# A change to a kernel

A Trainium2 kernel in raw Bass. Each change is traced through the code before it is run; then its result is given, and at the end why.

## The inputs

From the reference program:

~~~python
D_MODEL = 1024
BATCH = 1
SEQ = 256
DEPTH = 2
HEAD_DIM = 64
ATT_HEADS = D_MODEL // HEAD_DIM
ATT_WIDTH = ATT_HEADS * HEAD_DIM
ROT_DIM = HEAD_DIM // 4
ROPE_THETA = 500000.0
DILATED_PATTERNS = ((128, 1), (512, 4), (2048, 16))
MAX_REACH = 2048
Q_BLOCK = 128
SSM_WIDTH = D_MODEL // 2
SSM_GROUP = 16
SSM_GROUPS = SSM_WIDTH // SSM_GROUP
SSM_STATE = 64
POOL_WIDTH = 2 * D_MODEL
POOL_WINDOWS = (2, 4, 8, 16)
POOL_GROUP = POOL_WIDTH // len(POOL_WINDOWS)
EVEN_IN = 4 * ATT_WIDTH + 2 * SSM_WIDTH
EVEN_OUT = ATT_WIDTH + SSM_WIDTH
ODD_IN = 2 * POOL_WIDTH
N_EVEN = (DEPTH + 1) // 2
N_ODD = DEPTH // 2
RMS_EPS = 1e-6
RET_HEAD_DIM = 128
RET_WIDTH = D_MODEL // 2
RET_HEADS = RET_WIDTH // RET_HEAD_DIM
HGRN_HEAD_DIM = 128
HGRN_WIDTH = D_MODEL - RET_WIDTH
HGRN_HEADS = HGRN_WIDTH // HGRN_HEAD_DIM
MIX_WIDTH = RET_WIDTH + HGRN_WIDTH
IN_WIDTHS = [RET_WIDTH] * 4 + [HGRN_WIDTH] * 5
IN_COLS = sum(IN_WIDTHS)
RET_CHUNK = 128
HGRN_CHUNK = 64
ROPE_BASE = 10000.0
def setup_inputs(seed=0):
    out = dict(first_inputs(seed))
    for name, value in second_inputs(seed + 1).items():
        if name != "x":
            out[name + "_2"] = value
    return out
def setup_inputs(seed=0):
    import zlib
    import numpy as np
    out = dict(_drawn_inputs(seed))
    spreads = {}
    factors = {'ssm_a_re': 8.0,
     'ssm_glu_b': 5.917,
     'norm1_g_2': 2.822,
     'ret_norm_g_2': 6.363,
     'hgrn_norm_g_2': 6.573,
     'lower_bounds_2': 8.0,
     'norm2_g_2': 4.292,
     'final_norm_g_2': 2.832}
    for name, (base, spread) in spreads.items():
        noise = np.random.default_rng([zlib.crc32(name.encode()), seed]).standard_normal(out[name].shape)
        drawn = base * np.exp(spread * noise) if base else spread * noise
        out[name] = __import__('jax').numpy.asarray(drawn.astype(out[name].dtype))
    for name, factor in factors.items():
        out[name] = (out[name] * factor).astype(out[name].dtype)
    return out
~~~

## The kernel

This version passes the check below. Parts that the changes do not touch are left out, as marked.

~~~python
from contextlib import ExitStack
import math
import numpy as np
import concourse.bass as bass
from concourse import mybir
F32 = mybir.dt.float32
U8 = mybir.dt.uint8
ALU = mybir.AluOpType
ACT = mybir.ActivationFunctionType
X = mybir.AxisListType.X
P = 128
S = 256
D = 1024
NT = S // P
DC = D // P
HEADS, HD = 16, 64
ROT = HD // 4
SSM_W, SSM_G, SSM_H, SSM_N = 512, 32, 16, 64
SSM_TILES = SSM_G * SSM_N // P
WINDOWS = (2, 4, 8, 16)
POOL_W = 2048
RH, RD = 4, 128
LEVELS = 8
NE, CAP, FF = 16, 32, 1024
EPS = 1e-6
RING = 6
SLOT = 4096
MASKED = -1e30
ROUND = 12582912.0
TURN = 6.283185
VEC = {}
# ... lines 32 to 38 left out
NVEC = _at
CON = {}
# ... lines 41 to 45 left out
NCON = _at
# ... lines 47 to 52 left out
    mult = (d <= 128).astype(float) + ((d % 4 == 0) & (d <= 512)) + ((d % 16 == 0) & (d <= 2048))
# ... lines 54 to 86 left out
STATE_SLOT = [4 * i // 3 for i in range(SSM_TILES + 2)]
HEAD_STEPS = {8: (0, 1, 2, 3, 4), 9: (4, 6, 8, 10, 11), 10: (11, 13, 15, 17, 18)}
class Chain:
    def __init__(self, eng, sem):
        self.eng, self.sem, self.n = eng, sem, 0
    def go(self, ins):
        self.n += 1
        ins.then_inc(self.sem, 1)
    def settle(self):
        self.eng.wait_ge(self.sem, self.n)
    def link(self, ins):
        self.go(ins)
        self.settle()
def build(nc, a, out, upto=99):
    with ExitStack() as ctx:
        def sb(name, shape, dt=F32):
            return ctx.enter_context(nc.sbuf_tensor(name, shape, dt))
        def sem(name):
            return ctx.enter_context(nc.semaphore(name))
        ring = sb("ring", [P, RING, SLOT])
        x = sb("x", [P, NT, D])
        xs = sb("xs", [P, NT, D])
        xT = sb("xT", [P, DC, S])
        row = sb("row", [P, D])
        vec = sb("vec", [P, NVEC])
        con = sb("con", [P, NCON])
        ssq = sb("ssq", [P, NT])
        std = sb("std", [P, NT])
        rstd = sb("rstd", [P, NT])
        WORK = 17920
        work = sb("work", [P, WORK])
        DP = [ctx.enter_context(nc.psum_tensor(f"dense{i}", [P, 2, 512], F32)) for i in range(2)]
        WB = [ctx.enter_context(nc.psum_tensor(f"bank{i}", [P, 512], F32)) for i in range(4)]
        def vc(name, c=None):
            lo, hi = VEC[name]
            return vec[:, lo:hi] if c is None else vec[:, lo + c:lo + c + 1]
        def cn(name):
            lo, hi = CON[name]
            return con[:, lo:hi]
        ident = cn("ident")
        def area(at, pattern, **sizes):
            n = 1
            for v in sizes.values():
                n *= v
            assert at + n <= WORK, (at, n)
            return work[:, at:at + n].rearrange(pattern, **sizes)
# ... lines 133 to 163 left out
        erec = area(15936, "p (h i) -> p h i", h=HEADS, i=NT)
        att = xs
        u_tok = area(0, "p (i n) -> p i n", i=NT, n=POOL_W)
        gT = area(4096, "p (c s) -> p c s", c=16, s=S)
        mixT = area(8192, "p (c s) -> p c s", c=16, s=S)
        poolm = area(12288, "p (w n) -> p w n", w=4, n=3 * P)
        rq_tok = area(0, "p (i n) -> p i n", i=NT, n=512)
        rk_tok = area(1024, "p (i n) -> p i n", i=NT, n=512)
        rv_tok = area(2048, "p (i n) -> p i n", i=NT, n=512)
        v2_tok = area(3072, "p (i n) -> p i n", i=NT, n=512)
        rgT = area(4096, "p (h s) -> p h s", h=RH, s=S)
        hgT = area(5120, "p (h s) -> p h s", h=RH, s=S)
        Q2_AT, K2_AT = 6144, 8192
# ... lines 177 to 181 left out
        DEC_AT = [13312, 15360, 16384, 16896, 17152, 17280, 17344]
# ... lines 183 to 214 left out
        units = []
        def by_columns(w, rows, lo, n):
            return w[0:rows, lo:lo + n].rearrange("(k p) n -> p k n", p=P), rows // P, n
        def by_rows(w, k0, nk):
            return w[k0 * P:(k0 + nk) * P, :].rearrange("(k p) n -> p k n", p=P), nk, w.shape[1]
        wi = a["even_w_in"][0]
# ... lines 221 to 230 left out
        FIRST2, OUT2, MOE = [], [], []
        for l in range(2):
            FIRST2.append(len(units))
            for lo in (3584, 2048, 2560, 3072, 0, 512, 1024, 1536, 4096):
                units.append(by_columns(a["w_in_2"][l], D, lo, 512))
            OUT2.append(len(units))
            for k in range(2):
                units.append(by_rows(a["w_out_2"][l], 4 * k, 4))
            MOE.append(len(units))
            units += [None] * (6 * NE)
        landed = [sem(f"landed{i}") for i in range(RING)]
        unit_done = sem("unit_done")
        def slot_of(u):
            _, k, n = units[u]
            return ring[:, u % RING, 0:k * n].rearrange("p (k n) -> p k n", k=k)
        small_in = sem("small_in")
        x_in = sem("x_in")
        bmat_in = sem("bmat_in")
        cmat_in = sem("cmat_in")
        pool_in = sem("pool_in")
        row_in = sem("row_in")
# ... lines 252 to 258 left out
        xT_ready = sem("xT_ready")
        dense_out = sem("dense_out")
        eps_set = sem("eps_set")
        gated = sem("gated")
# ... lines 263 to 334 left out
        mix_sb = sem("mix_sb")
        def halves(t, half, right):
            return t.rearrange("p (m r n) -> p m r n", r=2, n=half)[:, :, int(right), :]
        block = ctx.enter_context(nc.Block())
        @block.sync
        def _(sp):
            sp.dma_start(x[:], a["x"][0].rearrange("(i p) n -> p i n", p=P)).then_inc(x_in, 16)
            sp.dma_start(vec[:], a["vectors"]).then_inc(small_in, 16)
            sp.dma_start(con[:], a["constants"]).then_inc(small_in, 16)
            sp.wait_ge(x_in, 16)
            def load(u):
                src, k, n = units[u]
                if u >= RING:
                    sp.wait_ge(unit_done, u - RING + 1)
                sp.dma_start(slot_of(u), src).then_inc(landed[u % RING], 16)
            for u in range(FIRST2[0]):
                load(u)
            for l in range(2):
                for u in range(FIRST2[l], MOE[l]):
                    load(u)
                halves = [a[n][l].rearrange("e (p k) n -> e p k n", k=DC) for n in ("w_gate_2", "w_up_2")]
                down = a["w_down_2"][l].rearrange("e (q p b) n -> e p q b n", p=P, b=2)
                with sp.Fori(0, NE) as e:
                    for j in range(6):
                        s = (MOE[l] + j) % RING
                        sp.wait_ge(unit_done, e * 6 + (MOE[l] + j - RING + 1))
                        if j < 4:
                            src = halves[j % 2][bass.ds(e, 1), :, 4 * (j // 2):4 * (j // 2) + 4, :]
                            src, dst = src.rearrange("o p k n -> (o p) k n"), ring[:, s, :].rearrange("p (k n) -> p k n", k=4)
                        else:
                            src = down[bass.ds(e, 1), :, 2 * (j - 4):2 * (j - 4) + 2, :, :]
                            src = src.rearrange("o p q b n -> (o p) q (b n)")
                            dst = ring[:, s, :].rearrange("p (q n) -> p q n", q=2)
                        sp.dma_start(dst, src).then_inc(landed[s], 16)
            sp.wait_ge(final_done, NT)
            sp.dma_start(out.rearrange("(i p) n -> p i n", p=P), xs[:]).then_inc(out_sent, 16)
            sp.wait_ge(out_sent, 16)
        @block.gpsimd
        def _(gp):
# ... lines 374 to 382 left out
            for i in range(SSM_TILES):
# ... lines 384 to 389 left out
                if i >= 2:
                    gp.wait_ge(cs_ready, i - 1)
                g.tensor_tensor(frac[i % 2], turns, whole, ALU.subtract).then_inc(frac_ready, 1)
                gp.wait_ge(frac_ready, i + 1)
            for w, t in enumerate((q_tok, k_tok)):
                gp.wait_ge(dense_out, 3 + 2 * w)
                hv = t.rearrange("p i (h c) -> p i h c", c=HD)
                for i in range(NT):
# ... lines 398 to 404 left out
                    own.link(g.tensor_tensor(t4[3], x1, ss, ALU.mult))
                    g.tensor_tensor(x1, t4[0], t4[1], ALU.subtract).then_inc(rope_done, 1)
                    g.tensor_tensor(x2, t4[2], t4[3], ALU.add).then_inc(rope_done, 1)
                    gp.wait_ge(rope_done, 4 * w + 2 * i + 2)
# ... lines 409 to 414 left out
            for l in range(2):
                for w, t in enumerate((rq_tok, rk_tok)):
                    gp.wait_ge(dense_out, 26 + 11 * l + 7 + w)
                    hv = t.rearrange("p i (h c) -> p i h c", c=RD)
                    for i in range(NT):
# ... lines 420 to 426 left out
                        own.link(g.tensor_tensor(t4[3], x1, ss, ALU.mult))
                        g.tensor_tensor(x1, t4[0], t4[1], ALU.subtract).then_inc(rot_done, 1)
                        g.tensor_tensor(x2, t4[2], t4[3], ALU.add).then_inc(rot_done, 1)
                        n_rot += 2
# ... lines 431 to 446 left out
        def _(act):
# ... lines 448 to 453 left out
            def load_sqrt():
                own.link(s.activation(warm[:], eps[:], ACT.Sqrt))
            def rms(i, src):
                own.link(s.activation(xs[:, i, :], src, ACT.Square, accum_out=ssq[:, i:i + 1]))
                s.activation(std[:, i:i + 1], ssq[:, i:i + 1], ACT.Sqrt, scale=1.0 / D, bias=eps[:]).then_inc(std_ready, 1)
            def norm_between(last, k):
                load_sqrt()
                for i in range(NT):
                    if i == 0:
                        act.wait_ge(tile0_ps, k)
                    else:
                        act.wait_ge(unit_done, last + 1)
                    rms(i, DP[i][:].rearrange("p a b -> p (a b)"))
                    act.wait_ge(x_ready, 2 * (k - 1) + i + 1)
                    rms(i, x[:, i, :])
            def tok_out(u, dst, lo, scale=1.0, d=None):
                act.wait_ge(unit_done, u + 1)
                s.activation(dst[:, :, lo:lo + 512], DP[u % 2 if d is None else d][:], ACT.Copy, scale=scale).then_inc(dense_out, 1)
            def t_out(u, dst, c0, func=ACT.Copy, d=None):
                act.wait_ge(unit_done, u + 1)
                s.activation(dst[:, c0:c0 + 4, :], DP[u % 2 if d is None else d][:].rearrange("p b (c s) -> p (b c) s", c=2),
                             func).then_inc(dense_out, 1)
# ... lines 476 to 490 left out
            def sincos(i):
                act.wait_ge(frac_ready, i + 1)
                if i >= 2:
                    act.wait_ge(cs_used, i - 1)
                s.activation(cs[i % 2], frac[i % 2], ACT.Sin, scale=TURN).then_inc(cs_ready, 1)
            def exps(h):
                act.wait_ge(sc_max, 2 * h + 2)
                s.activation(esc[h % 2][:, 0:1, :], esc[h % 2][:, 0:1, :], ACT.Exp, scale=-1.0,
                             bias=nmax[:, h, 0:1], accum_out=esum[:, h, 0:1]).then_inc(sc_exp, 1)
                s.activation(esc[h % 2][:, 1:3, :], esc[h % 2][:, 1:3, :], ACT.Exp, scale=-1.0,
                             bias=nmax[:, h, 1:2], accum_out=esum[:, h, 1:2]).then_inc(sc_exp, 1)
# ... lines 502 to 516 left out
            for b in range(8):
                act.wait_ge(qk_ps, b + 1)
                dst = (qT if b < 4 else kT)[:, 2 * (b % 4):2 * (b % 4) + 2, :]
                s.activation(dst, WB[b % 4][:].rearrange("p (c s) -> p c s", c=2), ACT.Copy).then_inc(qk_sb, 1)
            t_out(7, gsT, 0, ACT.Silu)
            for h in range(HEAD_STEPS[8][-1] - 1):
                exps(h)
            act.wait_ge(unit_done, 9)
            for c in range(4):
                s.activation(sg[:, c, :], DP[0][:, c // 2, (c % 2) * S:(c % 2 + 1) * S], ACT.Sigmoid,
                             bias=vc("glu_b", c)).then_inc(dense_out, 1)
            for n in (9, 10):
                for h in range(HEAD_STEPS[n - 1][-1] - 1, min(HEAD_STEPS[n][-1] - 1, HEADS)):
                    exps(h)
                t_out(n, gaT, 4 * (n - 9), ACT.Silu)
            norm_between(13, 1)
            for g in range(4):
                tok_out(14 + g, u_tok, 512 * g)
                for b in range(2):
                    act.wait_ge(mix_ps, 2 * g + b + 1)
                    s.activation(mixT[:, 4 * g + 2 * b:4 * g + 2 * b + 2, :],
                                 WB[(2 * g + b) % 4][:].rearrange("p (c s) -> p c s", c=2), ACT.Copy).then_inc(mix_sb, 1)
            for g in range(4):
                t_out(18 + g, gT, 4 * g, ACT.Silu)
            norm_between(29, 2)
            act.wait_ge(lb_diff, 1)
            s.activation(lbt[:, 1, :], lbt[:, 0, :], ACT.Sigmoid).then_inc(lb_sig, 1)
            s.activation(lbt[:, 2, :], lbt[:, 0, :], ACT.Sigmoid, scale=-1.0).then_inc(lb_sig, 1)
            for l in range(2):
                u = FIRST2[l]
                tok_out(u, v2_tok, 0, d=0)
                t_out(u + 1, qs, 0, ACT.Silu, d=1)
                for d in range(2):
                    act.wait_ge(unit_done, u + d + 3)
                    z = DP[d][:].rearrange("p b (c s) -> p (b c) s", c=2)
                    s.activation(decays[:, 1 - d], z, ACT.Sigmoid).then_inc(dense_out, 1)
# ... lines 553 to 560 left out
                for w, t in enumerate((rqT, rkT)):
                    act.wait_ge(rt_ps, 2 * l + w + 1)
                    for b in range(2):
                        s.activation(t[:, 2 * b:2 * b + 2, :], WB[b][:].rearrange("p (c s) -> p c s", c=2),
                                     ACT.Copy).then_inc(rt_sb, 1)
                t_out(u + 7, rgT, 0, ACT.Silu, d=1)
                act.wait_ge(rp_ps, RH * (l + 1))
# ... lines 568 to 582 left out
                with act.Fori(0, NE) as e:
                    act.wait_ge(unit_done, e * 6 + (MOE[l] + 4))
                    s.activation(sgate, WB[0][:, 0:256], ACT.Silu).then_inc(sg_sb, 1)
                    act.wait_ge(gt_ps, e + ((NE + 1) * l + 2))
                    s.activation(wselT, WB[1][:, 256:512].rearrange("p (i s) -> p i s", i=NT), ACT.Copy).then_inc(gt_sb, 1)
                    act.wait_ge(ht_ps, e + (NE * l + 1))
                    s.activation(hidT, WB[2][:, 0:256].rearrange("p (b c) -> p b c", b=2), ACT.Copy).then_inc(ht_sb, 1)
                load_sqrt()
                for i in range(NT):
# ... lines 592 to 594 left out
        def _(dve):
# ... lines 596 to 600 left out
            def inverse(i):
                count["std"] += 1
                dve.wait_ge(std_ready, count["std"])
                own.link(v.reciprocal(rstd[:, i:i + 1], std[:, i:i + 1]))
            def normalise(i):
                inverse(i)
                ts(xs[:, i, :], x[:, i, :], rstd[:, i:i + 1], None, ALU.mult).then_inc(xs_ready, 1)
            def gain_out(i, name):
                for half in range(2):
                    count["xt"] += 1
                    dve.wait_ge(xt_ps, count["xt"])
                    g = vc(name)[:, 4 * half:4 * half + 4].unsqueeze(2).to_broadcast([P, 4, P])
                    tt(xT[:, 4 * half:4 * half + 4, i * P:(i + 1) * P],
                       WB[2 * i + half][:].rearrange("p (c s) -> p c s", c=4), g, ALU.mult).then_inc(xT_ready, 1)
            def norm_between(k, name):
                dve.wait_ge(row_in, 16 * k)
                for i in range(NT):
                    inverse(i)
                    stt(xs[:, i, :], DP[i][:].rearrange("p b n -> p (b n)"), rstd[:, i:i + 1], row[:], ALU.mult,
                        ALU.mult).then_inc(dense_out, 1)
                    dve.wait_ge(dense_out, {1: 14, 2: 24}[k] + i + 1)
                    tt(x[:, i, :], x[:, i, :], xs[:, i, :], ALU.add).then_inc(x_ready, 1)
                    dve.wait_ge(x_ready, 2 * (k - 1) + i + 1)
                    normalise(i)
                    gain_out(i, name)
            for i in range(NT):
                normalise(i)
            dve.wait_ge(small_in, 32)
            for i in range(NT):
                gain_out(i, "pre0")
            def sm(n):
                return small[:, n, :]
# ... lines 633 to 648 left out
            own.link(tt(sm(8), sm(8), sm(10), ALU.subtract))
            tt(sm(9), sm(0), sm(11), ALU.subtract).then_inc(tiny_v, 1)
            dve.wait_ge(tiny, 4)
            own.link(tt(sm(6), sm(4), sm(6), ALU.subtract))
# ... lines 653 to 655 left out
            def effective_c():
# ... lines 657 to 681 left out
                own.link(tt(t2, cmat[:, 1], kr, ALU.mult))
                stt(ceff[:, 1], t1, -1.0, t2, ALU.mult, ALU.subtract).then_inc(ceff_ready, 1)
                dve.wait_ge(ceff_ready, 1)
            for i in range(SSM_TILES):
# ... lines 686 to 704 left out
                if i >= 2:
                    dve.wait_ge(y_ps, i - 1)
                tt(state[i % 2][:, 0, :], mulc[:, 0, :], muls[:, 1, :], ALU.subtract).then_inc(state_ready, 1)
                tt(state[i % 2][:, 1, :], mulc[:, 1, :], muls[:, 0, :], ALU.add).then_inc(state_ready, 1)
                dve.wait_ge(state_ready, 2 * i + 2)
# ... lines 710 to 716 left out
            def spread_heads(hb):
                dve.wait_ge(pv_done, 4 * hb + 4)
                own.link(v.reciprocal(erec[:, 4 * hb:4 * hb + 4, :], esum[:, 4 * hb:4 * hb + 4, :]))
                for i in range(NT):
                    src = WB[3][:].rearrange("p (h i n) -> p i h n", h=4, i=NT)[:, i]
                    rec = erec[:, 4 * hb:4 * hb + 4, i:i + 1].to_broadcast([P, 4, HD])
                    tt(att[:, i, 256 * hb:256 * hb + 256].rearrange("p (h n) -> p h n", h=4), src, rec,
                       ALU.mult).then_inc(o_sb, 1)
# ... lines 725 to 746 left out
                    tt(gsT, gsT, sg, ALU.mult).then_inc(ssm_done, 1)
            spread_heads(3)
            for b in range(4):
                dve.wait_ge(at_ps, b + 1)
                tt(mT0[:, 2 * b:2 * b + 2, :], WB[b][:].rearrange("p (c s) -> p c s", c=2),
                   gaT[:, 2 * b:2 * b + 2, :], ALU.mult).then_inc(at_sb, 1)
            norm_between(1, "pre1")
            for g in range(4):
                dve.wait_ge(unit_done, 23 + g)
                d = DP[g % 2]
                for c in range(4):
                    ins = stt(gT[:, 4 * g + c, :], d[:, c // 2, (c % 2) * S:(c % 2 + 1) * S], vc("pscale", 4 * g + c),
                              gT[:, 4 * g + c, :], ALU.mult, ALU.mult).then_inc(gated, 1)
            norm_between(2, "n1_0")
            tt(lbt[:, 0, :], vc("lb1"), vc("lb0"), ALU.subtract).then_inc(lb_diff, 1)
            v.memset(ones[:], 1.0).then_inc(zero_set, 1)
            for l in range(2):
                u, DO = FIRST2[l], 26 + 11 * l
                dve.wait_ge(dense_out, DO + 6)
                if l == 1:
# ... lines 767 to 792 left out
                for n in range(2, LEVELS + 1):
# ... lines 794 to 796 left out
                    M = 2 * nb
# ... lines 798 to 832 left out
                for i in range(NT):
                    if i == 0:
                        dve.wait_ge(tile0_ps, 3 + l)
                    else:
                        dve.wait_ge(unit_done, MOE[l])
                    tt(x[:, i, :], x[:, i, :], DP[i][:].rearrange("p b n -> p (b n)"), ALU.add).then_inc(x_ready, 1)
                    dve.wait_ge(x_ready, 5 + 6 * l + i)
                    normalise(i)
# ... lines 841 to 867 left out
                with dve.Fori(0, NE) as e:
                    dve.wait_ge(ge_ps, e + ((NE + 1) * l + 2))
                    tt(xeT, WB[1][:, 0:256].rearrange("p (k c) -> p k c", k=DC), g2, ALU.mult).then_inc(xe_sb, 1)
                    dve.wait_ge(sg_sb, e + (NE * l + 1))
                    tt(hid.rearrange("p m b -> p (m b)"), sgate, WB[0][:, 256:512], ALU.mult).then_inc(hid_sb, 1)
                    dve.wait_ge(unit_done, e * 6 + (MOE[l] + 6))
                    v.tensor_copy(ye, WB[3][:, 0:256]).then_inc(ye_sb, 1)
                dve.wait_ge(sc_y, NE * (l + 1))
                for i in range(NT):
                    for b in range(2):
                        tt(x[:, i, 512 * b:512 * b + 512].rearrange("p (r n) -> p r n", r=2),
                           x[:, i, 512 * b:512 * b + 512].rearrange("p (r n) -> p r n", r=2),
                           DP[b][:, :, 256 * i:256 * i + 256], ALU.add).then_inc(x_ready, 1)
                dve.wait_ge(x_ready, 10 + 6 * l)
                if l == 0:
# ... lines 883 to 887 left out
            for i in range(NT):
                inverse(i)
                stt(xs[:, i, :], x[:, i, :], rstd[:, i:i + 1], row[:], ALU.mult, ALU.mult).then_inc(final_done, 1)
        @block.tensor
        def _(pe):
            mm, tr = nc.tensor.matmul, nc.tensor.transpose
            def arrived(u):
                pe.wait_ge(landed[u % RING], 16 * (u // RING + 1))
            def ahead(slots, n):
                if n < len(slots):
                    for step in slots[n]:
                        step()
            def token_unit(u, act_T, d, slots=()):
                w = slot_of(u)
                nk = units[u][1]
                arrived(u)
                for i in range(NT):
                    for k in range(nk):
                        if k % (nk // 2) == 0:
                            ahead(slots, 2 * i + k // (nk // 2))
                        last = mm(d[:, i, :], act_T[:, k, i * P:(i + 1) * P], w[:, k, :], start=k == 0, stop=k == nk - 1)
                last.then_inc(unit_done, 1)
            def t_unit(u, act_T, d, slots=()):
                w = slot_of(u)
                nk = units[u][1]
                arrived(u)
                for c in range(4):
                    ahead(slots, c)
                    for k in range(nk):
                        last = mm(d[:, c // 2, (c % 2) * S:(c % 2 + 1) * S], w[:, k, c * P:(c + 1) * P],
                                  act_T[:, k, :], start=k == 0, stop=k == nk - 1)
                last.then_inc(unit_done, 1)
            def rows_unit(u, act_T, first, last_unit):
                w = slot_of(u)
                arrived(u)
                for i in range(NT):
                    for n in range(2):
                        for k in range(4):
                            last = mm(DP[i][:, n, :], act_T[k][:, i * P:(i + 1) * P], w[:, k, 512 * n:512 * n + 512],
                                      start=first and k == 0, stop=last_unit and k == 3)
                    if i == 0 and last_unit:
                        last.then_inc(tile0_ps, 1)
                last.then_inc(unit_done, 1)
            count = {"xs": 0, "xT": 0}
            def transpose_x(i):
                count["xs"] += 1
                pe.wait_ge(xs_ready, count["xs"])
                for half in range(2):
                    for c in range(4):
                        last = tr(WB[2 * i + half][:, c * P:(c + 1) * P],
                                  xs[:, i, (4 * half + c) * P:(4 * half + c + 1) * P], ident)
                    last.then_inc(xt_ps, 1)
            def tile_in_xT():
                count["xT"] += 2
                pe.wait_ge(xT_ready, count["xT"])
            def second_tile():
                transpose_x(1)
                tile_in_xT()
# ... lines 946 to 950 left out
            def bu(i):
                c, j = i // 4, i % 4
                if i >= 2:
                    pe.wait_ge(bu_used, i - 1)
                r = slice(32 * j, 32 * j + 32)
                for f in range(2):
                    last = mm(WB[i % 2][:, f * S:(f + 1) * S], bmat[r, c, f, :], uT[r, c, :], start=True, stop=True)
                last.then_inc(bu_ps, 1)
            def cy(i):
                c, j = i // 4, i % 4
                pe.wait_ge(state_ready, 2 * i + 2)
                if i == 0:
                    pe.wait_ge(ceff_ready, 1)
                if j == 0 and c >= 2:
                    pe.wait_ge(yd_ready, c - 1)
                o = WB[2 + c % 2][32 * j:32 * j + 32, 0:S]
                mm(o, ceff[:, 0, i, :], state[i % 2][:, 0, :], start=True, stop=False)
                mm(o, ceff[:, 1, i, :], state[i % 2][:, 1, :], start=False, stop=True).then_inc(y_ps, 1)
            def state_step(n):
                if n < SSM_TILES:
                    bu(n)
                if n >= 2:
                    cy(n - 2)
            def qk_transposes(b):
                src = q_tok if b < 4 else k_tok
                if b == 0:
                    pe.wait_ge(rope_done, 8)
                    pe.wait_ge(yd_ready, 4)
                if b >= 4:
                    pe.wait_ge(qk_sb, b - 3)
                for c in range(2):
                    for i in range(NT):
                        ch = 2 * (b % 4) + c
                        last = tr(WB[b % 4][:, (2 * c + i) * P:(2 * c + i + 1) * P], src[:, i, ch * P:(ch + 1) * P], ident)
                last.then_inc(qk_ps, 1)
            def head_step(h):
                if h == 0:
                    pe.wait_ge(qk_sb, 8)
                if h < HEADS:
# ... lines 990 to 992 left out
                    mm(WB[h % 2][:, 0:P], qT[r, c, 0:P], kT[r, c, 0:P], start=True, stop=True)
                    mm(WB[h % 2][:, P:3 * P], qT[r, c, P:S], kT[r, c, :], start=True, stop=True).then_inc(sc_ps, 1)
                if 1 <= h <= HEADS:
                    g = h - 1
# ... lines 997 to 1002 left out
                if h >= 2:
# ... lines 1004 to 1011 left out
                    mm(o[:, 1, :], e[:, 1, :], vh[:, 0, :], start=True, stop=False)
                    mm(o[:, 1, :], e[:, 2, :], vh[:, 1, :], start=False, stop=True).then_inc(pv_done, 1)
            def at(step, n):
                return lambda: step(n)
            read_out = (1, 2, 3, 4, 5, 6, 7, 8, 12, 13, 14)
# ... lines 1017 to 1049 left out
            pe.wait_ge(pool_in, 16)
            for g in range(4):
                if g >= 2:
                    pe.wait_ge(dense_out, 16 + g - 1)
                if g == 1:
                    pe.wait_ge(dense_out, 16)
                token_unit(14 + g, xT, DP[g % 2], [[], [], [second_tile], []] if g == 0 else ())
                pe.wait_ge(dense_out, 16 + g + 1)
                for b in range(2):
                    n = 2 * g + b
                    if n >= 4:
                        pe.wait_ge(mix_sb, n - 3)
                    for c in range(2):
                        ch = 4 * g + 2 * b + c
                        o = WB[n % 4][:, c * S:(c + 1) * S]
                        mm(o, u_tok[:, 0, ch * P:(ch + 1) * P], poolm[:, g, 0:S], start=True, stop=False)
                        last = mm(o[:, P:S], u_tok[:, 1, ch * P:(ch + 1) * P], poolm[:, g, S:3 * P], start=False,
                                  stop=True)
                    last.then_inc(mix_ps, 1)
            for g in range(4):
                pe.wait_ge(dense_out, 16 + 4 + g - 1)
                t_unit(18 + g, xT, DP[g % 2])
            for g in range(4):
                if g < 2:
                    pe.wait_ge(dense_out, 16 + 8 - 1 + g)
                else:
                    pe.wait_ge(gated, 4 * (g - 1))
                pe.wait_ge(mix_sb, 2 * g + 2)
                t_unit(22 + g, mixT[:, 4 * g:4 * g + 4, :], DP[g % 2])
            pe.wait_ge(gated, 16)
            for n in range(4):
                rows_unit(26 + n, [gT[:, 4 * n + c, :] for c in range(4)], n == 0, n == 3)
            for l in range(2):
                u, DO = FIRST2[l], 26 + 11 * l
                transpose_x(0)
                tile_in_xT()
                if l == 1:
                    second_tile()
                def level(n):
                    pe.wait_ge(lv_ready, LEVELS * l + max(n, 1))
# ... lines 1090 to 1108 left out
                def hgrn_out():
                    pe.wait_ge(lv_sb, 18 * (l + 1))
                    for j in range(NT):
                        for h in range(RH):
                            o, c = WB[2 + j][:, h * P:(h + 1) * P], slice(h * P, (h + 1) * P)
                            mm(o, pairs[:, j, h, :], v2_tok[:, j, c], start=True, stop=False)
                            last = mm(o, cross[:, 1 - j, h, :], v2_tok[:, 1 - j, c], start=False, stop=True)
                    last.then_inc(ho_ps, 1)
                def ret_transposes(w):
                    pe.wait_ge(rot_done, 8 * (l + 1))
                    if w == 1:
                        pe.wait_ge(rt_sb, 4 * l + 2)
                    for h in range(RH):
                        for i in range(NT):
                            c = (h % 2) * S + i * P
                            last = tr(WB[h // 2][:, c:c + P], (rq_tok, rk_tok)[w][:, i, h * P:(h + 1) * P], ident)
                    last.then_inc(rt_ps, 1)
                def ret_scores(h):
                    if h == 0:
                        pe.wait_ge(rt_sb, 4 * (l + 1))
                    if h >= 2:
                        pe.wait_ge(rs_sb, RH * l + h - 1)
                    for i in range(NT):
                        last = mm(WB[h % 2][:, i * S:(i + 1) * S], rkT[:, h, i * P:(i + 1) * P], rqT[:, h, :],
                                  start=True, stop=True)
                    last.then_inc(rs_ps, 1)
                def ret_out(h):
                    if h == 0:
                        pe.wait_ge(mix_tok, 4 * l + 2)
                        pe.wait_ge(dense_out, DO + 9)
                    pe.wait_ge(rs_sb, RH * l + h + 1)
                    for j in range(NT):
                        for i in range(NT):
                            last = mm(WB[2 + j][:, h * P:(h + 1) * P], rsc[h % 2][:, i, j * P:(j + 1) * P],
                                      rv_tok[:, i, h * P:(h + 1) * P], start=i == 0, stop=i == 1)
                    last.then_inc(rp_ps, 1)
# ... lines 1145 to 1194 left out
                with pe.Fori(0, NE) as e:
                    one = e + (NE * l + 1)
                    pe.wait_ge(csel_sb, one)
                    for k in range(DC):
                        for i in range(NT):
                            last = mm(WB[1][:, k * CAP:(k + 1) * CAP], xs[:, i, k:D:DC], csel[:, i, :], start=i == 0,
                                      stop=i == 1)
                    last.then_inc(ge_ps, 1)
                    pe.wait_ge(xe_sb, one)
                    for j in range(4):
                        s = (MOE[l] + j) % RING
                        pe.wait_ge(landed[s], e * 16 + 16 * ((MOE[l] + j) // RING + 1))
                        for k in range(4):
                            for q in range(4):
                                last = mm(WB[0][32 * q:32 * q + 32, 256 * (j % 2):256 * (j % 2) + 256],
                                          xeT[:, 4 * (j // 2) + k, :],
                                          ring[:, s, k * D + 256 * q:k * D + 256 * q + 256],
                                          start=j == 0 and k == 0, stop=j >= 2 and k == 3, skip_group_check=True)
                        last.then_inc(unit_done, 1)
                    pe.wait_ge(wsel_sb, e * 2 + (2 * NE * l + 2))
                    for i in range(NT):
                        last = tr(WB[1][:, 256 + i * P:256 + (i + 1) * P], wsel[:, i].rearrange("p q c -> p (q c)"), ident)
                    last.then_inc(gt_ps, 1)
                    pe.wait_ge(hid_sb, one)
                    for b in range(2):
                        last = tr(WB[2][:, b * P:(b + 1) * P], hid[:, :, b], ident)
                    last.then_inc(ht_ps, 1)
                    pe.wait_ge(ht_sb, one)
                    for j in range(2):
                        s = (MOE[l] + 4 + j) % RING
                        pe.wait_ge(landed[s], e * 16 + 16 * ((MOE[l] + 4 + j) // RING + 1))
                        for qq in range(2):
                            for b in range(2):
                                q = 2 * j + qq
                                for r in range(4):
                                    w = qq * 2 * FF + b * FF + 256 * r
                                    last = mm(WB[3][32 * r:32 * r + 32, 0:256], hidT[:, b, 32 * q:32 * q + 32],
                                              ring[:, s, w:w + 256], start=q == 0 and b == 0, stop=q == 3 and b == 1,
                                              skip_group_check=True)
                        last.then_inc(unit_done, 1)
                    pe.wait_ge(ye_sb, one)
                    pe.wait_ge(gt_sb, one)
# ... lines 1237 to 1242 left out
_WEIGHTS = ["x", "post_norm", "even_w_in", "ssm_glu_w", "even_w_out", "odd_w_in", "pool_w", "odd_w_out", "w_in_2",
# ... lines 1244 to 1249 left out
    parts = {"pre0": cols(g["pre_norm"][0]), "pre1": cols(g["pre_norm"][1]),
             "pscale": cols(g["pool_scale"][0]), "glu_b": cols(g["ssm_glu_b"][0]), "ssm_d": cols(g["ssm_d"][0]),
             "lb0": cols(g["lower_bounds_2"][0]), "lb1": cols(g["lower_bounds_2"][1]),
             "a_re": states(g["ssm_a_re"][0]), "a_im": states(g["ssm_a_im"][0]),
             "log_dt": states(np.repeat(g["ssm_log_dt"][0], SSM_N))}
# ... lines 1255 to 1274 left out
def kernel(**inputs):
    import concourse.bacc as _bacc
    from concourse.bass_utils import run_bass_kernel_spmd as _run
    nc = _bacc.Bacc("TRN2", target_bir_lowering=False, num_devices=1)
    arrays, args = {}, {}
    for name, v in layout(inputs).items():
        arrays[f"in_{name}"] = v
        args[name] = nc.dram_tensor(f"in_{name}", v.shape, mybir.dt.from_np(v.dtype), kind="ExternalInput").ap()
    out = nc.dram_tensor("out", (1, S, D), F32, kind="ExternalOutput").ap()
    build(nc, args, out[0])
    r = _run(nc, [arrays], core_ids=[0])
    return r.results[0]["out"]
~~~

## The check

Each version is built for the chip and then run in the instruction-level simulator with its race detector on. The run must end, and the outputs must be finite and agree with the reference within bounds. A version can fail by a data race, a semaphore race, a deadlock, NaN or inf, wrong values, a read of memory that it has not written, or a refusal by the build. The simulator fills memory that was never written with NaN and refuses most reads of bytes that still belong to an earlier tile. The race detector takes semaphore waits and drains, with what follows from them, as order. Queue order serves between TensorE's matmuls and transposes, except in the row-tile case below; on another engine it does not order a compute instruction's write after an earlier compute instruction's read, whatever the distance. It also counts as data races, when nothing orders them, two engines on one PSUM bank and 32-partition quadrant, reads included; two matmuls from different row tiles of one tiling mode into one bank and quadrant; and two Pool instructions in which different Q7 cores both read or both write the same 16 partitions, the cores being counted from each operand's start partition. A wait on an engine's compute instruction covers its earlier compute instructions. Most reads of SBUF or PSUM bytes last written under another tensor's name are refused, padding included.

## Change 1, to the kernel above

~~~diff
--- before.py
+++ after.py
@@ -4,6 +4,7 @@
 import concourse.bass as bass
 from concourse import mybir
 F32 = mybir.dt.float32
+F32R = mybir.dt.float32r
 U8 = mybir.dt.uint8
 ALU = mybir.AluOpType
 ACT = mybir.ActivationFunctionType
@@ -103,18 +104,18 @@
             return ctx.enter_context(nc.sbuf_tensor(name, shape, dt))
         def sem(name):
             return ctx.enter_context(nc.semaphore(name))
-        ring = sb("ring", [P, RING, SLOT])
+        WORK = 17920
+        shared = [("ring", [P, RING, SLOT]), ("xs", [P, NT, D]), ("xT", [P, DC, S]), ("work", [P, WORK])]
+        with ExitStack() as names:
+            ring, xs, xT, work = [names.enter_context(nc.sbuf_tensor(n, shape, F32)) for n, shape in shared]
+        ring_r, xs_r, xT_r, work_r = [sb(n + "_parts", shape, F32R) for n, shape in shared]
         x = sb("x", [P, NT, D])
-        xs = sb("xs", [P, NT, D])
-        xT = sb("xT", [P, DC, S])
         row = sb("row", [P, D])
         vec = sb("vec", [P, NVEC])
         con = sb("con", [P, NCON])
         ssq = sb("ssq", [P, NT])
         std = sb("std", [P, NT])
         rstd = sb("rstd", [P, NT])
-        WORK = 17920
-        work = sb("work", [P, WORK])
         DP = [ctx.enter_context(nc.psum_tensor(f"dense{i}", [P, 2, 512], F32)) for i in range(2)]
         WB = [ctx.enter_context(nc.psum_tensor(f"bank{i}", [P, 512], F32)) for i in range(4)]
         def vc(name, c=None):
@@ -167,6 +168,10 @@
         gT = area(4096, "p (c s) -> p c s", c=16, s=S)
         mixT = area(8192, "p (c s) -> p c s", c=16, s=S)
         poolm = area(12288, "p (w n) -> p w n", w=4, n=3 * P)
+        part = lambda at: work_r[:, at:at + 4096].rearrange("p (c s) -> p c s", c=16)
+        mix_hi, mix_lo = part(8192), part(13824)
+        g_hi, g_lo = part(0), part(4096)
+        x_lo = xs_r[:].rearrange("p i (c s) -> p c i s", c=DC)
         rq_tok = area(0, "p (i n) -> p i n", i=NT, n=512)
         rk_tok = area(1024, "p (i n) -> p i n", i=NT, n=512)
         rv_tok = area(2048, "p (i n) -> p i n", i=NT, n=512)
@@ -240,9 +245,24 @@
             units += [None] * (6 * NE)
         landed = [sem(f"landed{i}") for i in range(RING)]
         unit_done = sem("unit_done")
-        def slot_of(u):
+        SPLIT = range(14, 30)
+        user, place, count_in, loads = [], [], [], [0] * RING
+        for u in range(len(units)):
+            place.append(len(user))
+            loads[place[u] % RING] += 1
+            count_in.append(loads[place[u] % RING])
+            user += [u, u] if u in SPLIT else [u]
+        def free_at(t):
+            return user[t - RING] + 1 if t >= RING else None
+        def slot_of(u, parts=None):
             _, k, n = units[u]
-            return ring[:, u % RING, 0:k * n].rearrange("p (k n) -> p k n", k=k)
+            of = lambda mem, t: mem[:, t % RING, 0:k * n].rearrange("p (k n) -> p k n", k=k)
+            return (of(ring_r, place[u] + 1), of(ring_r, place[u])) if parts else of(ring, place[u])
+        hi_done = sem("hi_done")
+        lo_done = sem("lo_done")
+        mix_lo_done = sem("mix_lo_done")
+        g_hi_done = sem("g_hi_done")
+        g_lo_done = sem("g_lo_done")
         small_in = sem("small_in")
         x_in = sem("x_in")
         bmat_in = sem("bmat_in")
@@ -344,9 +364,9 @@
             sp.wait_ge(x_in, 16)
             def load(u):
                 src, k, n = units[u]
-                if u >= RING:
-                    sp.wait_ge(unit_done, u - RING + 1)
-                sp.dma_start(slot_of(u), src).then_inc(landed[u % RING], 16)
+                if place[u] >= RING:
+                    sp.wait_ge(unit_done, free_at(place[u]))
+                sp.dma_start(slot_of(u), src).then_inc(landed[place[u] % RING], 16)
             for u in range(FIRST2[0]):
                 load(u)
             for l in range(2):
@@ -356,7 +376,7 @@
                 down = a["w_down_2"][l].rearrange("e (q p b) n -> e p q b n", p=P, b=2)
                 with sp.Fori(0, NE) as e:
                     for j in range(6):
-                        s = (MOE[l] + j) % RING
+                        s = place[MOE[l] + j] % RING
                         sp.wait_ge(unit_done, e * 6 + (MOE[l] + j - RING + 1))
                         if j < 4:
                             src = halves[j % 2][bass.ds(e, 1), :, 4 * (j // 2):4 * (j // 2) + 4, :]
@@ -529,15 +549,29 @@
                 for h in range(HEAD_STEPS[n - 1][-1] - 1, min(HEAD_STEPS[n][-1] - 1, HEADS)):
                     exps(h)
                 t_out(n, gaT, 4 * (n - 9), ACT.Silu)
+            def high_part(u):
+                act.wait_ge(landed[place[u] % RING], 16 * count_in[u])
+                act.wait_ge(unit_done, free_at(place[u] + 1))
+                s.activation(slot_of(u, True)[0], slot_of(u), ACT.Copy).then_inc(hi_done, 1)
+            high_part(14)
+            high_part(15)
             norm_between(13, 1)
             for g in range(4):
+                high_part(16 + g)
                 tok_out(14 + g, u_tok, 512 * g)
                 for b in range(2):
                     act.wait_ge(mix_ps, 2 * g + b + 1)
-                    s.activation(mixT[:, 4 * g + 2 * b:4 * g + 2 * b + 2, :],
+                    s.activation(mix_hi[:, 4 * g + 2 * b:4 * g + 2 * b + 2, :],
                                  WB[(2 * g + b) % 4][:].rearrange("p (c s) -> p c s", c=2), ACT.Copy).then_inc(mix_sb, 1)
             for g in range(4):
+                high_part(20 + g)
                 t_out(18 + g, gT, 4 * g, ACT.Silu)
+            for g in range(4):
+                high_part(24 + g)
+                act.wait_ge(gated, 4 * (g + 1))
+                s.activation(g_hi[:, 4 * g:4 * g + 4, :], gT[:, 4 * g:4 * g + 4, :], ACT.Copy).then_inc(g_hi_done, 1)
+            high_part(28)
+            high_part(29)
             norm_between(29, 2)
             act.wait_ge(lb_diff, 1)
             s.activation(lbt[:, 1, :], lbt[:, 0, :], ACT.Sigmoid).then_inc(lb_sig, 1)
@@ -605,11 +639,19 @@
             def normalise(i):
                 inverse(i)
                 ts(xs[:, i, :], x[:, i, :], rstd[:, i:i + 1], None, ALU.mult).then_inc(xs_ready, 1)
-            def gain_out(i, name):
+            def gain_out(i, name, split=False):
                 for half in range(2):
                     count["xt"] += 1
                     dve.wait_ge(xt_ps, count["xt"])
                     g = vc(name)[:, 4 * half:4 * half + 4].unsqueeze(2).to_broadcast([P, 4, P])
+                    if split:
+                        c = slice(4 * half, 4 * half + 4)
+                        full = xs[:].rearrange("p i (c s) -> p c i s", c=DC)[:, c, i, :]
+                        hi = xT_r[:, c, i * P:(i + 1) * P]
+                        own.link(tt(full, WB[2 * i + half][:].rearrange("p (c s) -> p c s", c=4), g, ALU.mult))
+                        own.link(v.tensor_copy(hi, full))
+                        tt(x_lo[:, c, i, :], full, hi.bitcast(F32), ALU.subtract).then_inc(xT_ready, 1)
+                        continue
                     tt(xT[:, 4 * half:4 * half + 4, i * P:(i + 1) * P],
                        WB[2 * i + half][:].rearrange("p (c s) -> p c s", c=4), g, ALU.mult).then_inc(xT_ready, 1)
             def norm_between(k, name):
@@ -622,7 +664,7 @@
                     tt(x[:, i, :], x[:, i, :], xs[:, i, :], ALU.add).then_inc(x_ready, 1)
                     dve.wait_ge(x_ready, 2 * (k - 1) + i + 1)
                     normalise(i)
-                    gain_out(i, name)
+                    gain_out(i, name, name == "pre1")
             for i in range(NT):
                 normalise(i)
             dve.wait_ge(small_in, 32)
@@ -750,13 +792,34 @@
                 dve.wait_ge(at_ps, b + 1)
                 tt(mT0[:, 2 * b:2 * b + 2, :], WB[b][:].rearrange("p (c s) -> p c s", c=2),
                    gaT[:, 2 * b:2 * b + 2, :], ALU.mult).then_inc(at_sb, 1)
+            def low_part(u):
+                dve.wait_ge(hi_done, u - SPLIT[0] + 1)
+                tt(slot_of(u, True)[1], slot_of(u), slot_of(u, True)[0].bitcast(F32), ALU.subtract).then_inc(lo_done, 1)
+            low_part(14)
+            low_part(15)
             norm_between(1, "pre1")
             for g in range(4):
+                low_part(16 + g)
+                for b in range(2):
+                    n = 2 * g + b
+                    dve.wait_ge(mix_sb, n + 1)
+                    c = slice(2 * n, 2 * n + 2)
+                    tt(mix_lo[:, c, :], WB[n % 4][:].rearrange("p (c s) -> p c s", c=2), mix_hi[:, c, :].bitcast(F32),
+                       ALU.subtract).then_inc(mix_lo_done, 1)
+            for g in range(4):
+                low_part(20 + g)
+            for g in range(4):
+                low_part(24 + g)
                 dve.wait_ge(unit_done, 23 + g)
                 d = DP[g % 2]
                 for c in range(4):
                     ins = stt(gT[:, 4 * g + c, :], d[:, c // 2, (c % 2) * S:(c % 2 + 1) * S], vc("pscale", 4 * g + c),
                               gT[:, 4 * g + c, :], ALU.mult, ALU.mult).then_inc(gated, 1)
+                dve.wait_ge(g_hi_done, g + 1)
+                c = slice(4 * g, 4 * g + 4)
+                tt(g_lo[:, c, :], gT[:, c, :], g_hi[:, c, :].bitcast(F32), ALU.subtract).then_inc(g_lo_done, 1)
+            low_part(28)
+            low_part(29)
             norm_between(2, "n1_0")
             tt(lbt[:, 0, :], vc("lb1"), vc("lb0"), ALU.subtract).then_inc(lb_diff, 1)
             v.memset(ones[:], 1.0).then_inc(zero_set, 1)
@@ -892,37 +955,59 @@
         def _(pe):
             mm, tr = nc.tensor.matmul, nc.tensor.transpose
             def arrived(u):
-                pe.wait_ge(landed[u % RING], 16 * (u // RING + 1))
+                if u in SPLIT:
+                    pe.wait_ge(lo_done, u - SPLIT[0] + 1)
+                else:
+                    pe.wait_ge(landed[place[u] % RING], 16 * count_in[u])
             def ahead(slots, n):
                 if n < len(slots):
                     for step in slots[n]:
                         step()
+            def products(o, x_parts, y_parts, start, stop):
+                mm(o, x_parts[0], y_parts[0], start=start, stop=False)
+                mm(o, x_parts[0], y_parts[1], start=False, stop=False)
+                return mm(o, x_parts[1], y_parts[0], start=False, stop=stop)
             def token_unit(u, act_T, d, slots=()):
-                w = slot_of(u)
+                w = slot_of(u, u in SPLIT)
                 nk = units[u][1]
                 arrived(u)
                 for i in range(NT):
                     for k in range(nk):
                         if k % (nk // 2) == 0:
                             ahead(slots, 2 * i + k // (nk // 2))
-                        last = mm(d[:, i, :], act_T[:, k, i * P:(i + 1) * P], w[:, k, :], start=k == 0, stop=k == nk - 1)
+                        if u in SPLIT:
+                            last = products(d[:, i, :], [t[:, k, i * P:(i + 1) * P] for t in act_T[:1]] +
+                                            [act_T[1][:, k, i, :]], [t[:, k, :] for t in w], k == 0, k == nk - 1)
+                        else:
+                            last = mm(d[:, i, :], act_T[:, k, i * P:(i + 1) * P], w[:, k, :], start=k == 0, stop=k == nk - 1)
                 last.then_inc(unit_done, 1)
             def t_unit(u, act_T, d, slots=()):
-                w = slot_of(u)
+                w = slot_of(u, u in SPLIT)
                 nk = units[u][1]
                 arrived(u)
                 for c in range(4):
                     ahead(slots, c)
                     for k in range(nk):
+                        if u in SPLIT:
+                            last = products(d[:, c // 2, (c % 2) * S:(c % 2 + 1) * S].rearrange("p (i s) -> p i s", i=NT),
+                                            [t[:, k, c * P:(c + 1) * P] for t in w],
+                                            [act_T[0][:, k, :].rearrange("p (i s) -> p i s", i=NT), act_T[1][:, k]],
+                                            k == 0, k == nk - 1)
+                            continue
                         last = mm(d[:, c // 2, (c % 2) * S:(c % 2 + 1) * S], w[:, k, c * P:(c + 1) * P],
                                   act_T[:, k, :], start=k == 0, stop=k == nk - 1)
                 last.then_inc(unit_done, 1)
             def rows_unit(u, act_T, first, last_unit):
-                w = slot_of(u)
+                w = slot_of(u, u in SPLIT)
                 arrived(u)
                 for i in range(NT):
                     for n in range(2):
                         for k in range(4):
+                            if u in SPLIT:
+                                last = products(DP[i][:, n, :], [t[k][:, i * P:(i + 1) * P] for t in act_T],
+                                                [t[:, k, 512 * n:512 * n + 512] for t in w], first and k == 0,
+                                                last_unit and k == 3)
+                                continue
                             last = mm(DP[i][:, n, :], act_T[k][:, i * P:(i + 1) * P], w[:, k, 512 * n:512 * n + 512],
                                       start=first and k == 0, stop=last_unit and k == 3)
                     if i == 0 and last_unit:
@@ -1053,12 +1138,12 @@
                     pe.wait_ge(dense_out, 16 + g - 1)
                 if g == 1:
                     pe.wait_ge(dense_out, 16)
-                token_unit(14 + g, xT, DP[g % 2], [[], [], [second_tile], []] if g == 0 else ())
+                token_unit(14 + g, (xT_r, x_lo), DP[g % 2], [[], [], [second_tile], []] if g == 0 else ())
                 pe.wait_ge(dense_out, 16 + g + 1)
                 for b in range(2):
                     n = 2 * g + b
                     if n >= 4:
-                        pe.wait_ge(mix_sb, n - 3)
+                        pe.wait_ge(mix_lo_done, n - 3)
                     for c in range(2):
                         ch = 4 * g + 2 * b + c
                         o = WB[n % 4][:, c * S:(c + 1) * S]
@@ -1068,17 +1153,18 @@
                     last.then_inc(mix_ps, 1)
             for g in range(4):
                 pe.wait_ge(dense_out, 16 + 4 + g - 1)
-                t_unit(18 + g, xT, DP[g % 2])
+                t_unit(18 + g, (xT_r, x_lo), DP[g % 2])
             for g in range(4):
                 if g < 2:
                     pe.wait_ge(dense_out, 16 + 8 - 1 + g)
                 else:
                     pe.wait_ge(gated, 4 * (g - 1))
-                pe.wait_ge(mix_sb, 2 * g + 2)
-                t_unit(22 + g, mixT[:, 4 * g:4 * g + 4, :], DP[g % 2])
-            pe.wait_ge(gated, 16)
+                pe.wait_ge(mix_lo_done, 2 * g + 2)
+                c = slice(4 * g, 4 * g + 4)
+                t_unit(22 + g, (mix_hi[:, c, :], mix_lo[:, c, :].rearrange("p c (i s) -> p c i s", i=NT)), DP[g % 2])
             for n in range(4):
-                rows_unit(26 + n, [gT[:, 4 * n + c, :] for c in range(4)], n == 0, n == 3)
+                pe.wait_ge(g_lo_done, n + 1)
+                rows_unit(26 + n, [[t[:, 4 * n + c, :] for c in range(4)] for t in (g_hi, g_lo)], n == 0, n == 3)
             for l in range(2):
                 u, DO = FIRST2[l], 26 + 11 * l
                 transpose_x(0)
@@ -1202,8 +1288,8 @@
                     last.then_inc(ge_ps, 1)
                     pe.wait_ge(xe_sb, one)
                     for j in range(4):
-                        s = (MOE[l] + j) % RING
-                        pe.wait_ge(landed[s], e * 16 + 16 * ((MOE[l] + j) // RING + 1))
+                        s = place[MOE[l] + j] % RING
+                        pe.wait_ge(landed[s], e * 16 + 16 * count_in[MOE[l] + j])
                         for k in range(4):
                             for q in range(4):
                                 last = mm(WB[0][32 * q:32 * q + 32, 256 * (j % 2):256 * (j % 2) + 256],
@@ -1221,8 +1307,8 @@
                     last.then_inc(ht_ps, 1)
                     pe.wait_ge(ht_sb, one)
                     for j in range(2):
-                        s = (MOE[l] + 4 + j) % RING
-                        pe.wait_ge(landed[s], e * 16 + 16 * ((MOE[l] + 4 + j) // RING + 1))
+                        s = place[MOE[l] + 4 + j] % RING
+                        pe.wait_ge(landed[s], e * 16 + 16 * count_in[MOE[l] + 4 + j])
                         for qq in range(2):
                             for b in range(2):
                                 q = 2 * j + qq
~~~

### Trace

1. Hunks in order.
   - `F32R` is added.
   - `ring`, `xs`, `xT` and `work` are allocated and freed. The same shapes are allocated again as F32R `_parts`.
   - `mix_hi`, `mix_lo`, `g_hi`, `g_lo` and `x_lo` are views of them.
   - Units 14 to 29 take two ring places each (`SPLIT`, `user`, `place`, `count_in`, `free_at`), and five semaphores are added.
   - Sync loads and the expert loop index by `place`.
   - ScalarE gains `high_part`, writes `mix_hi`, and copies `gT` to `g_hi`.
   - VectorE gains a split `gain_out`, `low_part`, `mix_lo` and `g_lo`.
   - TensorE uses `products` (three matmuls), waits `lo_done`, replaces `mix_sb` by `mix_lo_done`, and replaces `pe.wait_ge(gated, 16)` by `g_lo_done, n + 1`.
   - The expert `landed` waits use `count_in`.

2. Do the ring places agree on all engines? Units 0 to 13 have places 0 to 13. Unit 14 has 14 and 15, unit 15 has 16 and 17, unit 29 has 44 and 45, and unit 30 has 46. Unit 41 (`MOE[0]`, 30+9+2) has 57, slot 3. The expert loop waits `unit_done` for unit 35 at e=0, j=0. Place 57-6=51 belongs to unit 35, so this agrees. Each expert loads every slot once, so `e * 16 + 16 * count_in[...]` is exact. The count for l=1 starts at place 153 with the same differences. Closed.

3. Can a split slot be overwritten while live? Load 17 goes to place 20 and waits `free_at(20)` = user[14]+1 = 15, so unit 14 has finished with slot 2. `high_part(17)` writes place 21 after `unit_done` 15, and place 15 was unit 14's high part. Unit 14 itself waited `lo_done` 1, which follows `hi_done` 1 and the landing. Load 30 waits user[40]+1 = 28, and load 34 waits user[44]+1 = 30. Slot reuse is ordered.

4. Do the new waits form a cycle? `high_part(15)` needs `unit_done` 12. ScalarE has by then issued all exps (h below 16) and `t_out` 9 and 10, so TensorE can reach unit 11 as far as ScalarE matters. `high_part(17)` at g=1 needs unit 14, whose parts were made before `norm_between`. `high_part(18)` needs unit 15, and `tok_out(15)` came one trip earlier. `high_part(21)` needs unit 18, whose `lo_done` 5 comes from VectorE's g=2 trip. `high_part(24)` needs `unit_done` 22, which `t_out(21)` already waited for. `high_part(28)` needs user[37]... place 43 gives 43-6=37, unit 25, so 26. No cycle appears here.

5. Are bytes read under the name that wrote them? `full` in the split `gain_out` is written under `xs` and read under `xs`; `x_lo` then replaces it under `xs_parts`. TensorE reads `x_lo` and `xT_r`, both written under their own names. In `low_part`, the raw weights are read under `ring`, the high part under `ring_parts`, and the result lands under `ring_parts`. `gT` is read under `work` by ScalarE and VectorE before `g_lo` replaces it. Later writers (`norm_between(2)`, the loads) write again under the plain names before reads that are visible. The left-out lines cannot be checked.

6. Does `full` destroy columns still being transposed? Half 0 writes xs[:, i, 0:512] after that half's `xt_ps`, and half 1 reads only 512 to 1023. ScalarE's `rms(1, ...)` writes only xs[:, 1]. Closed by `dve.wait_ge(xt_ps, count["xt"])`.

7. Do the two `mixT` readers of WB collide? VectorE reads WB[n % 4] only after `mix_sb` n+1, when ScalarE's read is complete. TensorE reuses the bank for n=4 after `mix_lo_done` 1 and for n=7 after 4. `mix_lo` covers 13824 to 17920, exactly after `poolm` (12288+1536). `g_hi` lies over `u_tok`, whose last reader is covered by ScalarE's `mix_ps` 8. Closed.

8. What did the removed `pe.wait_ge(gated, 16)` protect besides `gT`? Units 22 and 24 write DP[0], units 23 and 25 write DP[1], and VectorE's `stt` reads `d = DP[g % 2]` with `.then_inc(gated, 1)`. Unit 24 waits `gated` 4 and unit 25 waits `gated` 8. So after unit 25 is issued, only the reads of units 22 and 23 are known complete. `rows_unit(26)` then writes both DP[0] and DP[1] from zero, with `first and k == 0` as start. The old wait covered the reads of units 24 and 25.

9. Does something new stand in its place? For n=0 TensorE waits `g_lo_done` 1, which VectorE raises at the end of its g=0 trip (`gated` 4). Then `arrived(26)` waits `lo_done` 26-14+1 = 13. That is `low_part(26)`, the first instruction of VectorE's g=2 trip, before `dve.wait_ge(unit_done, 25)` and before the four `stt` reads of DP[0]. `low_part(26)` needs `hi_done` 13. `high_part(26)` is at the head of ScalarE's g=2 trip, after `gated` 8 but before its wait for `gated` 12. Its own slot waits name place 39, user[33] = 23, so `unit_done` 24. None of these includes `gated` 12.

10. With real numbers on DP[0]: VectorE at g=2 issues `low_part(26)`, waits `unit_done` 25 and reads DP[0] four times. TensorE, once unit 25 is issued, needs only `g_lo_done` 1 and `lo_done` 13 before the first matmul of `rows_unit(26)` into DP[0][:, 0, :]. No wait leads from those reads to that write, so the bank access is unordered. The Trainium skill's PSUM page warns that a TensorE write against a VectorE read on one bank and quadrant is a collision, which the hardware does not arbitrate.

11. DP[1] at g=3: VectorE waits `lo_done`'s neighbour `hi_done` 14, then `unit_done` 26, then reads DP[1]. `rows_unit(26)` reaches i=1 after 24 matmuls with no further wait. `rows_unit(27)` waits `g_lo_done` 2 and `lo_done` 14, which is `low_part(27)`, still ahead of the g=3 reads. So unit 25's result can be overwritten before VectorE has scaled it. Only `g_lo_done` 4, before unit 29, covers all the reads, and by then the writes have been made.

12. Are other faults met sooner? Operands look legal: F32R tiles keep 4-byte size, the in-place subtracts are element for element, accumulation starts once per group, and no space is added. The builder's treatment of the freed names is not shown. Steps 8 to 11 hold on every schedule as a missing order, because no chain of semaphores leads from the g=2 and g=3 reads to `rows_unit(26)`. Wrong values could follow from the same overwrite, but the unordered PSUM access is expected to be reported first. The forecast is a data race on the DP banks.

Verdict before the run: it fails with a data race (chance of passing: 4 in 100).

### Result

The version failed with a data race.

~~~text
PsumBankConflict: PSUM bank conflict (core 0): PE WRITE(dense0) and the earlier DVE READ(dense0) both use PSUM bank 0, partitions 0-31, and nothing orders them: the earlier instruction is DVE instruction #366 and engine PE is only synchronized with DVE instructions through #364.
Prior Instruction I-1768 : DVE TensorScalarPtr out=[dt.float32@work_set+6400:[[17920, 128], [1, 256]]] in=[dt.float32@dense0_set+256:[[1024, 128], [1, 256]], dt.float32@vec_set+89:[[160, 128], [1, 1]], dt.float32@work_set+6400:[[17920, 128], [1, 256]]] op0=AluOpType.mult reverse0=False op1=AluOpType.mult reverse1=False apply_transpose=False is_tensor_scalar_addr=False is_scalar_tensor_tensor=True is_tensor_tensor_scan=False negate_second_output=False  update:S[gated]++1
Current Instruction I-3841 :  PE Matmult wait:S[lo_done]>=13 out=[dt.float32@dense0_set:[[1024, 128], [1, 512]]] in=[dt.float32r@ring_parts_set+12288:[[24576, 128], [1, 512]], dt.float32r@work_parts_set:[[17920, 128], [1, 128]]] start_tensor_calc=True stop_tensor_calc=False tile_size=(128, 128) tile_position=(0, 0) 
~~~

## Trying a fix

Steps 8 to 11 found this fault. The PE write to `dense0`, waiting only `lo_done` 13, is `rows_unit(26)`; DVE #366, incrementing `gated`, is the g=2 `stt`. PE knows DVE only through #364. The repair must cover all sixteen reads before either bank is written.

~~~diff
--- before.py
+++ after.py
@@ -1163,4 +1163,5 @@
                 c = slice(4 * g, 4 * g + 4)
                 t_unit(22 + g, (mix_hi[:, c, :], mix_lo[:, c, :].rearrange("p c (i s) -> p c i s", i=NT)), DP[g % 2])
+            pe.wait_ge(gated, 16)
             for n in range(4):
                 pe.wait_ge(g_lo_done, n + 1)
~~~

`gated` 16 follows every `stt` read of DP[0] and DP[1], so both banks are free before unit 26. The wait closes no cycle: `low_part(27)` and `high_part(27)` need at most `unit_done` 25, and the last reads need `unit_done` 26, all raised before it. The per-unit `g_lo_done` waits still order the operands. What remains is a fault in left-out lines, such as a later load over `mix_lo`, or a refusal over the paired names. Chance of passing: 77 in 100.

The patched version passed the check.

The pass confirms that the returned `pe.wait_ge(gated, 16)` cures the ordering fault in the simulator; the patched version was not run on a chip. "either bank" and "both banks" are false: the two dense tensors `[P, 2, 512]` span four banks. "The repair must cover all sixteen reads" before the first write is too strict: the writes into DP[0] need `gated` 12, and only those into DP[1] need 16. The patch keeps the split and gives up the overlap of unit 26's i=0 writes with the g=3 reads. Waits inside `rows_unit`, `gated` 12 before i=0 and 16 before i=1, would be another place.

## Why change 1 failed

The deciding rule is in the stated check: two engines on one PSUM bank and 32-partition quadrant need an order between them, reads included. The Trainium skill's PSUM page agrees. Before the change, the removed `pe.wait_ge(gated, 16)` gave that order for all sixteen scaling reads. By that page an overlap on a chip raises `PSUM_COLLISION` and can corrupt data, and an early write would destroy unscaled results. How often the timing meets it there is not run.

The trace in hindsight. The forecast of a data race on the DP banks was right. Step 9 decided it, by placing `low_part(26)` ahead of the g=2 reads.

Step 11 is false in "Only `g_lo_done` 4, before unit 29, covers all the reads": `rows_unit(28)` already waits `lo_done` 28-14+1 = 15, raised by `low_part(28)` after the whole g loop. The finding stands, since unit 26 writes both dense tensors earlier.

The DP[1] exposure is not in the message, so no run shows it; the patched version closes it with the same `gated` 16.

Step 5 rested partly on left-out lines, and step 12 left the freed names open; the passing check, with the same names, settles both, the first for the simulator only and the second for the build.

To carry over. When a wait is replaced by waits on a derived result, list every buffer that the old wait protected, PSUM banks still being read included, and check that, for each such buffer, some wait that follows its last read stands before the first write that reuses it. Not every new count has to follow every read.
